# A change to a kernel

A Trainium2 kernel in Tile for eight cores. Each change is traced through the code before it is run; then its result is given, and at the end why.

## The reference

~~~python
import jax, jax.numpy as jnp
from jax import lax
import numpy as np
D_MODEL = 2048
BATCH = 1
SEQ = 256
DEPTH = 1
CHUNK = 64
Q_BLOCK = 128
MIX_WIDTH = D_MODEL
EPS = 1e-6
MLA_HEADS = 8
MLA_Q_LORA = 512
MLA_KV_LORA = 256
MLA_NOPE = 128
MLA_ROPE = 64
MLA_V = 128
ROPE_BASE = 10000.0
SB_HEADS = 8
SB_DIM = 64
FOX_HEADS = 8
FOX_DIM = 64
IN_SIZES = (MLA_Q_LORA, MLA_KV_LORA, MLA_ROPE, 3 * SB_HEADS * SB_DIM, 3 * FOX_HEADS * FOX_DIM, FOX_HEADS)
IN_WIDTH = MLA_Q_LORA + MLA_KV_LORA + MLA_ROPE + 3 * SB_HEADS * SB_DIM + 3 * FOX_HEADS * FOX_DIM + FOX_HEADS
OUT_SIZES = (MLA_HEADS * MLA_V, SB_HEADS * SB_DIM, FOX_HEADS * FOX_DIM)
D_FF = 4 * D_MODEL
kernel_name = 'hybrid_mla_stickbreak_fox_block'
def rms_norm(x, g):
    xf = x.astype(jnp.float32)
    y = xf * lax.rsqrt(jnp.mean(xf * xf, axis=-1, keepdims=True) + EPS)
    return (y * g.astype(jnp.float32)).astype(x.dtype)
def split_sizes(p, sizes):
    idx, acc = [], 0
    for s in sizes[:-1]:
        acc += s
        idx.append(acc)
    return jnp.split(p, idx, axis=-1)
def rope_tables(seq_len, dim):
    pos = jnp.arange(seq_len, dtype=jnp.float32)
    inv = ROPE_BASE ** (-jnp.arange(0, dim, 2, dtype=jnp.float32) / dim)
    ang = pos[:, None] * inv[None, :]
    return jnp.cos(ang), jnp.sin(ang)
def apply_rope(x, cos, sin):
    x1, x2 = jnp.split(x.astype(jnp.float32), 2, axis=-1)
    return jnp.concatenate([x1 * cos - x2 * sin, x2 * cos + x1 * sin], axis=-1).astype(x.dtype)
def head_rms_norm(o, g):
    B, S, H, d = o.shape
    return rms_norm(o, g.reshape(H, d)).reshape(B, S, H * d)
def mla_attention(q_nope, q_rope, k_nope, k_rope, v):
    S = q_nope.shape[1]
    scale = (MLA_NOPE + MLA_ROPE) ** -0.5
    outs = []
    for i in range(S // Q_BLOCK):
        q0, q1 = i * Q_BLOCK, (i + 1) * Q_BLOCK
        s = (jnp.einsum('bqhd,bkhd->bhqk', q_nope[:, q0:q1], k_nope[:, :q1])
             + jnp.einsum('bqhd,bkd->bhqk', q_rope[:, q0:q1], k_rope[:, :q1])).astype(jnp.float32) * scale
        t_pos = jnp.arange(q0, q1)[:, None]
        s_pos = jnp.arange(q1)[None, :]
        allowed = s_pos < (t_pos // CHUNK + 1) * CHUNK
        p = jax.nn.softmax(jnp.where(allowed, s, -jnp.inf), axis=-1)
        outs.append(jnp.einsum('bhqk,bkhd->bqhd', p.astype(v.dtype), v[:, :q1]))
    return jnp.concatenate(outs, axis=1)
def stick_breaking_attention(q, k, v):
    S, d = q.shape[1], q.shape[3]
    scale = d ** -0.5
    outs = []
    for i in range(S // Q_BLOCK):
        q0, q1 = i * Q_BLOCK, (i + 1) * Q_BLOCK
        z = jnp.einsum('bqhd,bkhd->bhqk', q[:, q0:q1], k[:, :q1]).astype(jnp.float32) * scale
        t_pos = jnp.arange(q0, q1)[:, None]
        s_pos = jnp.arange(q1)[None, :]
        strict = s_pos < t_pos
        log_keep = jnp.where(strict, jax.nn.log_sigmoid(-z), 0.0)
        log_stick = lax.cumsum(log_keep, axis=3, reverse=True) - log_keep
        a = jnp.where(strict, jnp.exp(jax.nn.log_sigmoid(z) + log_stick), 0.0)
        outs.append(jnp.einsum('bhqk,bkhd->bqhd', a.astype(v.dtype), v[:, :q1]))
    return jnp.concatenate(outs, axis=1)
def forgetting_attention(q, k, v, log_f):
    S, d = q.shape[1], q.shape[3]
    scale = d ** -0.5
    F = jnp.swapaxes(jnp.cumsum(log_f, axis=1), 1, 2)
    outs = []
    for i in range(S // Q_BLOCK):
        q0, q1 = i * Q_BLOCK, (i + 1) * Q_BLOCK
        s = jnp.einsum('bqhd,bkhd->bhqk', q[:, q0:q1], k[:, :q1]).astype(jnp.float32) * scale
        s = s + F[:, :, q0:q1, None] - F[:, :, None, :q1]
        t_pos = jnp.arange(q0, q1)[:, None]
        s_pos = jnp.arange(q1)[None, :]
        p = jax.nn.softmax(jnp.where(s_pos <= t_pos, s, -jnp.inf), axis=-1)
        outs.append(jnp.einsum('bhqk,bkhd->bqhd', p.astype(v.dtype), v[:, :q1]))
    return jnp.concatenate(outs, axis=1)
def setup_float32(seed: int = 0) -> dict:
    key = jax.random.key(0)
    ks = jax.random.split(key, 20)
    n = jax.random.normal
    f32 = jnp.float32
    L, D = DEPTH, D_MODEL
    return {
        'x': n(ks[0], (BATCH, SEQ, D), f32),
        'c': n(ks[1], (BATCH, D), f32),
        'w_ada': n(ks[2], (L, D, 6 * D), f32) * (0.5 * D ** -0.5),
        'b_ada': n(ks[3], (L, 6 * D), f32) * 0.01,
        'norm_mix': 1.0 + 0.02 * n(ks[4], (L, D), f32),
        'w_in': n(ks[5], (L, D, IN_WIDTH), f32) * D ** -0.5,
        'q_norm': 1.0 + 0.02 * n(ks[6], (L, MLA_Q_LORA), f32),
        'w_uq': n(ks[7], (L, MLA_Q_LORA, MLA_HEADS * (MLA_NOPE + MLA_ROPE)), f32) * MLA_Q_LORA ** -0.5,
        'kv_norm': 1.0 + 0.02 * n(ks[8], (L, MLA_KV_LORA), f32),
        'w_ukv': n(ks[9], (L, MLA_KV_LORA, MLA_HEADS * (MLA_NOPE + MLA_V)), f32) * MLA_KV_LORA ** -0.5,
        'b_forget': 0.1 * n(ks[10], (L, FOX_HEADS), f32),
        'out_norm': 1.0 + 0.02 * n(ks[11], (L, MIX_WIDTH), f32),
        'w_out': n(ks[12], (L, MIX_WIDTH, D), f32) * MIX_WIDTH ** -0.5,
        'norm_ffn': 1.0 + 0.02 * n(ks[13], (L, D), f32),
        'w_ff1': n(ks[14], (L, D, D_FF), f32) * D ** -0.5,
        'w_ff2': n(ks[15], (L, D_FF, D), f32) * D_FF ** -0.5,
        'final_norm': 1.0 + 0.02 * n(ks[16], (D,), f32),
    }
def reference_float32(x, c, w_ada, b_ada, norm_mix, w_in, q_norm, w_uq, kv_norm, w_ukv, b_forget,
              out_norm, w_out, norm_ffn, w_ff1, w_ff2, final_norm):
    B, S, _ = x.shape
    cos, sin = rope_tables(S, MLA_ROPE)
    c_act = jax.nn.silu(c)
    for l in range(DEPTH):
        mod = c_act @ w_ada[l] + b_ada[l]
        sh_a, sc_a, g_a, sh_m, sc_m, g_m = [m[:, None, :] for m in jnp.split(mod, 6, axis=-1)]
        h = rms_norm(x, norm_mix[l]) * (1.0 + sc_a) + sh_a
        p = h @ w_in[l]
        p_cq, p_ckv, p_kr, p_sb, p_fox, p_f = split_sizes(p, IN_SIZES)
        q = (rms_norm(p_cq, q_norm[l]) @ w_uq[l]).reshape(B, S, MLA_HEADS, MLA_NOPE + MLA_ROPE)
        kv = (rms_norm(p_ckv, kv_norm[l]) @ w_ukv[l]).reshape(B, S, MLA_HEADS, MLA_NOPE + MLA_V)
        q_nope = q[..., :MLA_NOPE]
        q_rope = apply_rope(q[..., MLA_NOPE:], cos[None, :, None, :], sin[None, :, None, :])
        k_nope, v_mla = kv[..., :MLA_NOPE], kv[..., MLA_NOPE:]
        k_rope = apply_rope(p_kr, cos[None], sin[None])
        o_mla = mla_attention(q_nope, q_rope, k_nope, k_rope, v_mla)
        q_sb, k_sb, v_sb = [t.reshape(B, S, SB_HEADS, SB_DIM) for t in jnp.split(p_sb, 3, axis=-1)]
        o_sb = stick_breaking_attention(q_sb, k_sb, v_sb)
        q_fx, k_fx, v_fx = [t.reshape(B, S, FOX_HEADS, FOX_DIM) for t in jnp.split(p_fox, 3, axis=-1)]
        log_f = jax.nn.log_sigmoid((p_f + b_forget[l]).astype(jnp.float32))
        o_fx = forgetting_attention(q_fx, k_fx, v_fx, log_f)
        g_mla, g_sb, g_fx = split_sizes(out_norm[l], OUT_SIZES)
        o = jnp.concatenate([head_rms_norm(o_mla, g_mla), head_rms_norm(o_sb, g_sb),
                             head_rms_norm(o_fx, g_fx)], axis=-1)
        x = x + g_a * (o @ w_out[l])
        h = rms_norm(x, norm_ffn[l]) * (1.0 + sc_m) + sh_m
        x = x + g_m * (jnp.square(jax.nn.relu(h @ w_ff1[l])) @ w_ff2[l])
    return rms_norm(x, final_norm)
_drawn_inputs = setup_float32
def setup_float32(seed=0):
    import zlib
    import numpy as np
    out = dict(_drawn_inputs(seed))
    spreads = {}
    factors = {'b_ada': 2.997,
     'norm_mix': 8.0,
     'q_norm': 8.0,
     'kv_norm': 8.0,
     'b_forget': 8.0,
     'out_norm': 21.845,
     'norm_ffn': 16.76,
     'final_norm': 24.563}
    for name, (base, spread) in spreads.items():
        noise = np.random.default_rng([zlib.crc32(name.encode()), seed]).standard_normal(out[name].shape)
        drawn = base * np.exp(spread * noise) if base else spread * noise
        out[name] = __import__('jax').numpy.asarray(drawn.astype(out[name].dtype))
    for name, factor in factors.items():
        out[name] = (out[name] * factor).astype(out[name].dtype)
    return out
def setup_inputs():
    return {k: jnp.asarray(v).astype(jnp.bfloat16) for k, v in setup_float32(0).items()}
def reference(**inputs):
    out = reference_float32(**{k: v.astype(jnp.float32) for k, v in inputs.items()})
    return jax.tree.map(lambda v: v.astype(jnp.bfloat16), out)
~~~

## The kernel

This version passes the check below. Parts that the changes do not touch are left out, as marked.

~~~python
from contextlib import ExitStack
import numpy as np
import concourse.bass as bass
import concourse.tile as tile
from concourse import mybir
CORES = ("core_a", "core_b", "hbm")
BF = mybir.dt.bfloat16
F16 = mybir.dt.float16
F32 = mybir.dt.float32
ACT = mybir.ActivationFunctionType
OP = mybir.AluOpType
AX = mybir.AxisListType
ET = mybir.EngineType
EPS = 1e-6
NEG = -1e30
def input_shard_spec():
    return {
        "w_uq": (None, None, CORES),
        "w_ukv": (None, None, CORES),
        "w_out": (None, None, CORES),
        "norm_mix": (None, CORES),
        "norm_ffn": (None, CORES),
        "w_ff1": (None, None, CORES),
        "w_ff2": (None, CORES, None),
        "final_norm": (CORES,),
        "b_forget": (None, CORES),
    }
def rope_table():
    pos = np.arange(256, dtype=np.float32)
    inv = np.float32(10000.0) ** (-np.arange(0, 64, 2, dtype=np.float32) / np.float32(64))
    ang = pos[:, None] * inv[None, :].astype(np.float32)
    c, s = np.cos(ang).T, np.sin(ang).T
    return np.concatenate([c, c, s, s], axis=0).astype(np.float16)
def gate_rows():
    m = np.zeros((8, 128), np.float16)
    m[np.arange(8), 120 + np.arange(8)] = 1.0
    return m
def kernel(tc: tile.TileContext, ins: dict, outs: list) -> None:
    nc = tc.nc
    out = outs[0]
    V, S, G, T = nc.vector, nc.scalar, nc.gpsimd, nc.tensor
    table = nc.inline_tensor(rope_table())
    gates = nc.inline_tensor(gate_rows())
    def mm(o, lhsT, rhs, start, stop):
        return T.matmul(o, lhsT, rhs, start=start, stop=stop, skip_group_check=True)
    with ExitStack() as late:
# ... lines 47 to 49 left out
        def sb(shape, dt, name):
            return sp.tile(shape, dt, name=name, tag=name)
        early = tc.sbuf_pool(name="early", bufs=1)
        ep = early.__enter__()
        def eb(shape, dt, name, tag=None, bufs=1):
            return ep.tile(shape, dt, name=name, tag=tag or name, bufs=bufs)
        def acc(name, shape=(128, 512), dt=F32):
            return pp.tile(list(shape), dt, name=name, tag="acc")
        def tmp(name, shape=(128, 512), dt=F32):
            return pp.tile(list(shape), dt, name=name, tag="tmp")
        S.preload_act_table_set("natural_log_exp_and_others")
        cb = sb([128, 16], BF, "cb")
        S.dma_start(out=cb[:], in_=ins["c"][0].rearrange("(p k) -> p k", k=16))
        wukv = sb([128, 2, 256], BF, "wukv")
        S.dma_start(out=wukv[:], in_=ins["w_ukv"][0].rearrange("(k p) n -> p k n", p=128))
# ... lines 65 to 69 left out
        def after(d, i):
            tc.add_manual_dep(d.ins, i.ins.name,
                              mybir.DependencyInfo(mybir.DependencyClass.Sync, mybir.DependencyReason.DATA),
                              reason="keeps the DMA queues free for an exchange")
        def ld(o, i, depth=4, hold=None):
            d = nc.sync.dma_start(out=o, in_=i)
            if len(chain) >= depth:
                after(d, chain[-depth])
            if hold is not None:
                after(d, hold)
            chain.append(d)
            return d
# ... lines 82 to 84 left out
        def ada_tile(blk):
            return eb([128, 16, 256], BF, f"wa{blk}", tag="wa", bufs=4)
        def ada_load(blk, k0=0, k1=16, step=4, **kw):
            for k in range(k0, k1, step):
                ld(wa[blk][:, k:min(k + step, k1), :], wada[:, k:min(k + step, k1), bass.ds(pid * 256 + blk * 2048, 256)], **kw)
# ... lines 90 to 94 left out
        S.dma_start(out=vr[0:2, :], in_=ins["norm_mix"][0].rearrange("(k p) -> k p", p=128))
# ... lines 96 to 110 left out
        wo = sb([128, 16, 256], BF, "wo")
        w1 = sb([128, 8, 2, 1024], BF, "w1")
        w1src = ins["w_ff1"][0].rearrange("(r j p) n -> p r j n", p=128, j=2)
        w2a = sb([128, 8, 1024], BF, "w2a")
        w2src = ins["w_ff2"][0].rearrange("(k p) n -> p k n", p=128)
        def w2_load(dst, n):
            for k in (0, 2, 4, 6):
                ld(dst[:, k:k + 2, (n % 2) * 512:(n % 2) * 512 + 512], w2src[:, k:k + 2, n * 512:(n + 1) * 512])
        def w3_load(j, hold):
            for r0 in (0, 4):
                ld(w3[:, j, r0:r0 + 4, :], win[:, j, r0:r0 + 4, bass.ds(pid * 384 + 832, 384)], hold=hold)
                hold = None
        def loads_attention(hold):
            ld(wuq[:, :, 0:192], ins["w_uq"][0].rearrange("(k p) n -> p k n", p=128), hold=hold)
            nc.sync.dma_start(out=cs[:], in_=table[:, :])
            wa[2] = ada_tile(2)
            ada_load(2, 0, 12)
        def wo_load(b, hold=None):
            if b:
                ld(wo[b * 64 - 64:b * 64, 8:16, :],
                   ins["w_out"][0, 512 + b * 512:1024 + b * 512, :].rearrange("(r p) n -> p r n", p=64), hold=hold)
                return
            for r0 in (0, 4):
                ld(wo[:, r0:r0 + 4, :], ins["w_out"][0, r0 * 128:r0 * 128 + 512, :].rearrange("(r p) n -> p r n", p=128))
        def loads_rest(hold):
            ada_load(2, 12, 16, hold=hold)
            wa[4] = ada_tile(4)
            ada_load(4)
            wo_load(0)
            wo_load(1)
            wo_load(2)
            wa[3] = ada_tile(3)
            ada_load(3, 0, 4)
        def w1_load(j, rs, hold=None):
            for r in rs:
                ld(w1[:, r, j, :], w1src[:, r, j, :], hold=hold)
                hold = None
        def loads_ffn(hold):
            w1_load(0, range(2, 8), hold)
            w1_load(1, range(8))
            w2_load(w2a, 0)
            w2_load(w2a, 1)
        def select(t, pat, base, mul, op, f):
            G.affine_select(out=t, in_=t, pattern=pat, compare_op=op, fill=f, base=base, channel_multiplier=mul)
        def const(shape, dt, name, fill, sel=()):
            t = sb(shape, dt, name)
            G.memset(t[:], fill)
            for a in sel:
                select(t[:], *a)
            return t
        a2s = sb([128, 8, 128], F16, "a2s")
        V.memset(a2s[:], 0.0)
        eps = sb([128, 1], F32, "eps")
        V.memset(eps[:], EPS)
        one1 = sb([128, 1], F32, "one1")
        V.memset(one1[:], 1.0)
        ones = sb([128, 128], BF, "ones")
        V.memset(ones[:], 1.0)
        ident = const([128, 128], BF, "ident", 1.0, [([[-1, 128]], 0, 1, OP.is_equal, 0.0)])
        ident16 = sb([128, 128], F16, "ident16")
        V.tensor_copy(ident16[:], ident[:])
        filler = a2s[:].rearrange("p s n -> p (s n)")[:, 0:256]
        ssx_all = sb([128, 8, 2], F32, "ssx_all")
# ... lines 174 to 178 left out
        oa_all = sb([128, 8, 256], BF, "oa_all")
        ss_all = sb([8, 2, 256], BF, "ss_all")
        rs_all = [sb([128, 8, 256], BF, f"rs_all{h}") for h in range(2)]
        ss3_all = [sb([128, 8, 3], F32, f"ss3_all{h}") for h in range(2)]
        yfin = [sb([128, 8, 258], BF, f"yfin{h}") for h in range(2)]
        y_all = [t[:, :, 0:257] for t in yfin]
        fin = [t[:, :, 0:256] for t in yfin]
        shm_all = sb([128, 8, 2], BF, "shm_all")
        shared = [shm_all, ssx_all, *h_all, pg, ssp_all, a2r, ob_all, oa_all, ss_all, *rs_all, *ss3_all, *yfin]
        with tc.collective(replica_groups=[list(range(8))], sems=24, shared_outs=[t[:] for t in shared]) as cc:
            sems = list(cc.sems)
            def send(dst, src, repeat=None, rearrange=None):
                sem = sems.pop(0)
                inc = cc.remote_dma_broadcast_einops(dst, src, remote_sem=sem, repeat=repeat, rearrange=rearrange)
                cc.wait_inc(sem, inc, acquire=[dst])
            GATHER = "R p f -> S p R f"
            SCATTER = "R p S f -> S p R f"
# ... lines 196 to 210 left out
            ce = sb([128, 16], F32, "ce")
            S.activation(ce[:], cb[:], ACT.Exp, scale=-1.0)
            V.tensor_scalar_add(ce[:], ce[:], 1.0)
            V.reciprocal(ce[:], ce[:])
            ca = sb([128, 16], F16, "ca")
            V.tensor_mul(ca[:], ce[:], cb[:])
            mps = acc("mps")
            def mod_steps(k0, k1):
                for k in range(k0, k1):
                    for j in range(4):
                        mm(mps[:, j:j + 1], wa[1 - j // 2][:, k, (j % 2) * 128:(j % 2) * 128 + 128], ca[:, k:k + 1],
                           k == 0 and j == 0, k == 15)
            mod_steps(0, 8)
            rx = sb([128, 2], F32, "rx")
            V.reduce_sum(rx[:], ssx_all[:].rearrange("p r t -> p t r"), axis=AX.X)
            S.activation(rx[:], rx[:], ACT.Ln, scale=1.0 / 2048, bias=eps[:])
            S.activation(rx[:], rx[:], ACT.Exp, scale=-0.5)
            S.dma_start(out=gr[0:4, :], in_=ins["q_norm"][0].rearrange("(k p) -> k p", p=128))
            S.dma_start(out=gr[4:6, :], in_=ins["kv_norm"][0].rearrange("(k p) -> k p", p=128))
# ... lines 230 to 237 left out
            for t in range(2):
                V.tensor_scalar(xs[:, t, :], xo[:, t, :], rx[:, t:t + 1], None, op0=OP.mult)
            xsp = tmp("xsp", (128, 1024), F16)
            for j in range(2):
                for t in range(2):
                    T.transpose(xsp[:, j * 256 + t * 128:j * 256 + (t + 1) * 128], xs[:, t, j * 128:(j + 1) * 128], ident16[:])
            xsT = sb([128, 2, 256], F16, "xsT")
            V.tensor_copy(xsT[:], xsp[:, 0:512].rearrange("p (j n) -> p j n", j=2))
            vtp = tmp("vtp", (128, 1024), BF)
            T.transpose(vtp[:, 0:14], vr[:], ident[0:14, 0:14])
            vc = sb([128, 14], F32, "vc")
            V.tensor_copy(vc[:], vtp[:, 0:14])
            def bcol(b):
                return vc[:, 2 + b:14:6]
# ... lines 252 to 261 left out
            def h_of(j):
                ho = sb([128, 256], F16, f"ho{j}")
                op = V.tensor_scalar(ho[:], xsT[:, j, :], modc[:, j:j + 1], modc[:, 2 + j:3 + j], op0=OP.mult, op1=OP.add)
                send(h_all[j][:], ho[:], repeat=GATHER)
                return op
            w3_load(0, h_of(0))
            w3_load(1, None)
            xop = tmp("xop", (128, 1024), BF)
            for j in range(2):
                for t in range(2):
                    T.transpose(xop[:, j * 256 + t * 128:j * 256 + (t + 1) * 128], xo[:, t, j * 128:(j + 1) * 128], ident[:])
            xoT = sb([128, 2, 256], F32, "xoT")
            V.tensor_copy(xoT[:], xop[:, 0:512].rearrange("p (j n) -> p j n", j=2))
# ... lines 275 to 283 left out
            G.memset(blk[64:128, 64:128], 1.0)
            ones8 = const([8, 128], BF, "ones8", 1.0)
            fones = const([128, 128], BF, "fones", 1.0)
            G.memset(fones[:, 0:64], 0.0)
# ... lines 288 to 294 left out
            vb = const([128, 4, 128], BF, "vb", 0.0)
            warm = tmp("warm")
            for i in range(15):
                mm(warm[:, 0:256], ident16[:], filler, i == 0, i == 14)
            KS = [(j, r) for j in range(2) for r in range(8)]
            pm = acc("pm")
            p3 = [acc(f"p3{i}") for i in range(3)]
            p3.append(tmp("p3b"))
            def pm_step(k):
                j, r = KS[k]
                mm(pm[:, 0:256], wm[:, j, r, :], h_all[j][:, r, :], k == 0, k == 15)
            def p3_step(k, i):
                j, r = KS[k]
                if i < 2:
                    mm(p3[i][:, 0:256], w3[:, j, r, i * 128:(i + 1) * 128], h_all[j][:, r, :], k == 0, k == 15)
                    return
                for t in range(2):
                    mm(p3[2 + t][:, 0:128], w3[:, j, r, 256:384], h_all[j][:, r, t * 128:(t + 1) * 128], k == 0, k == 15)
            for k in range(8):
                pm_step(k)
            vtg = tmp("vtg", (128, 1024), BF)
            T.transpose(vtg[:, 0:8], gr[:], ident[0:8, 0:8])
            gc = sb([128, 8], F32, "gc")
            V.tensor_copy(gc[:], vtg[:, 0:8])
# ... lines 319 to 333 left out
            for k in (4, 5, 6, 7, 8, 9):
                if k == 6:
                    sst = tmp("sst")
                    mm(sst[0:1, 0:256], ones[:, 0:1], sqp[:], True, True)
                    sso = sb([1, 2, 256], BF, "sso")
                    S.copy(sso[:, 0, :], sst[0:1, 0:256])
                    V.tensor_sub(sso[:, 1, :], sst[0:1, 0:256], sso[:, 0, :])
                    send(ssp_all[:], sso[:], repeat="R p a f -> S (R p) a f")
                for i in range(3):
                    p3_step(k, i)
            vtp2 = tmp("vtp2", (128, 1024), BF)
            T.transpose(vtp2[:, 0:4], vr2[:], ident[0:4, 0:4])
            vc2 = sb([128, 4], F32, "vc2")
            V.tensor_copy(vc2[:], vtp2[:, 0:4])
# ... lines 348 to 353 left out
            def put(eng, pid_e, i, half, t):
                src = p3[i][:, t * 128:(t + 1) * 128] if i < 2 else p3[2 + t][:, 0:128]
                rows = slice(64 * t, 64 * t + 64)
                dst = a2s[rows, bass.ds((pid_e * 6 + 2 * i + half) & 7, 1), :]
                op = (V.tensor_copy if eng is V else S.copy)(dst, src[64 * half:64 * half + 64, :].unsqueeze(1))
                for o, e, u in puts:
                    if e is not eng and u == t:
                        tc.declare_no_dep(op.ins, o.ins, reason="different slots")
                puts.append((op, eng, t))
                return op
# ... lines 364 to 373 left out
            TILES = ((0, 128), (128, 256))
            st = tmp("st")
            gt = acc("gt")
            rp = tmp("rp")
            kps = acc("kps")
            qps = acc("qps")
            vps = acc("vps")
            z = tmp("z")
            fs = tmp("fs")
            for t in range(2):
                mm(gt[:, t:t + 1], pg[:, 7, t * 128:(t + 1) * 128], gsel[:], t == 0, True)
# ... lines 385 to 389 left out
            rkb = sb([128, 256], F32, "rkb")
            S.activation(rkb[:], st[:, 256:512], ACT.Ln, scale=4096.0 / 256, bias=eps[:])
            S.activation(rkb[:], rkb[:], ACT.Exp, scale=-0.5)
            rk = sb([128, 256], F16, "rk")
            V.tensor_mul(rk[:], gt[:, 256:512], cs[:])
# ... lines 395 to 404 left out
            S.activation(fa[:], fx[:], ACT.Abs)
            S.activation(fa[:], fa[:], ACT.Exp, scale=-1.0)
            qnT = sb([128, 256], F16, "qnT")
            S.copy(qnT[:], qps[:, 0:256])
            S.activation(fa[:], fa[:], ACT.Ln, bias=one1[:])
            rkk = sb([128, 256], F16, "rkk")
            S.copy(rkk[:], st[:, 0:256])
            for t in range(2):
                for a in range(2):
# ... lines 414 to 416 left out
            rc = sb([128, 4], F32, "rc")
            S.activation(rc[:], gt[:, 8:12], ACT.Ln, scale=4096.0 / 256, bias=eps[:])
            S.activation(rc[:], rc[:], ACT.Exp, scale=-0.5)
            ms_ = tmp("msc")
            for t, (lo, n) in enumerate(TILES):
                mm(ms_[:, lo + n - 128:lo + n], ident[:], mchunk[:], t == 0, False)
            for t in range(2):
                mm(z[:, 256 * t:256 * t + 128], ident[:], mstrict[:], t == 0, False)
            for t, (lo, n) in enumerate(TILES):
                qs = slice(t * 128, (t + 1) * 128)
                mm(ms_[:, lo:lo + n], rq[:, qs], rkk[:, 0:n], False, False)
                mm(ms_[:, lo:lo + n], qnT[:, qs], knT[:, 0:n], False, True)
            def got(t, p, rows=slice(0, 128)):
                e = ((p + 2) >> 3, (p >> 2) + 1, (((p + 6) >> 3) & 1) + 2)[t % 3]
                return a2r[rows, bass.ds(e + 4 * (t // 3), 1), :].squeeze(1)
# ... lines 432 to 434 left out
            def kq(i, eng, p, parts=((0, 0), (0, 1), (1, 0), (1, 1))):
                for a, h in parts:
                    dst, t, c = ((k3, 3 * i + 1, 32.0), (q3, 3 * i, 16.0))[a]
                    eng.tensor_scalar(dst[i][:, h * 128:(h + 1) * 128], got(t, p, slice(64 * h, 64 * h + 64)), c, None,
                                      op0=OP.mult)
            lf = sb([128, 2], F32, "lf")
            V.scalar_tensor_tensor(out=lf[:], in0=fx[:], scalar=0.0, in1=fa[:], op0=OP.max, op1=OP.add)
            kq(0, V, pid_v, ((0, 0), (0, 1)))
            lfh = sb([128, 2, 2], F16, "lfh")
            V.tensor_copy(lfh[:, 0, :], lf[:])
            kq(0, V, pid_v, ((1, 0), (1, 1)))
            V.tensor_sub(lfh[:, 1, :], lf[:], lfh[:, 0, :])
            kq(1, G, pid_g)
            mm(z[:, 0:256], k3[0][0:64, 0:128], q3[0][0:64, :], False, False)
            mm(z[:, 256:384], k3[0][0:64, 128:256], q3[0][0:64, 128:256], False, False)
            for t, (lo, n) in enumerate(TILES):
                mm(fs[:, lo + n - 128:lo + n], ident[:], mcaus[:], t == 0, False)
            for i in range(2):
                f0, f1 = (lfh[:, i, t:t + 1].to_broadcast([128, 128]) for t in range(2))
                mm(fs[:, 0:128], f0, ptri[:, 0:128], False, False)
                mm(fs[:, 128:384], f0, ptri[:], False, False)
                mm(fs[:, 256:384], f1, ptri[:, 0:128], False, False)
            for t in range(2):
                for k in range(2):
                    mm(vps[:, t * 128:(t + 1) * 128], pg[:, 4 + k, t * 128:(t + 1) * 128], wukv[:, k, 128:256], k == 0 and t == 0, k == 1)
            qsc = sb([128, 2], F32, "qsc")
            V.tensor_scalar(qsc[:], rc[:, 0:4:2], float(4096 * 192.0 ** -0.5), None, op0=OP.mult)
            for i in range(2):
                G.tensor_copy(v3[i][:], got(3 * i + 2, pid_g))
            def sm_max(sc, scale, name):
                mx = sb([128, 2], F32, name + "mx")
                for t, (lo, n) in enumerate(TILES):
                    V.reduce_max(mx[:, t:t + 1], sc[:, lo:lo + n], axis=AX.X)
                if scale is None:
                    V.tensor_scalar(mx[:], mx[:], -1.0, None, op0=OP.mult)
                else:
                    V.scalar_tensor_tensor(out=mx[:], in0=mx[:], scalar=-1.0, in1=scale[:], op0=OP.mult, op1=OP.mult)
                return mx
            def sm_exp(sc, mx, scale, name):
                pb = sb([128, 384], BF, name + "pb")
                for t, (lo, n) in enumerate(TILES):
                    S.activation(pb[:, lo:lo + n], sc[:, lo:lo + n], ACT.Exp, bias=mx[:, t:t + 1],
                                 scale=1.0 if scale is None else scale[:, t:t + 1])
                return pb
            pts = tmp("pts", (128, 1024), BF)
            def sm_t(pb, lo, name):
                for i in range(3):
                    T.transpose(pts[:, lo + i * 128:lo + (i + 1) * 128], pb[:, i * 128:(i + 1) * 128], ident[:])
                pT = sb([128, 384], BF, name + "pT")
                V.tensor_copy(pT[:], pts[:, lo:lo + 384])
                return pT
            last_op = [None]
            def weigh(o, v, w, first, final):
                mm(o[:, 0:256], v(0), w[:, 0:256], first, False)
                mm(o[:, 128:256], v(1), w[:, 256:384], False, final)
            def head_sq(o, l, name):
                so = sb([128, 256], BF, name + "so")
                l2 = sb([128, 256], BF, name + "l2")
                if name == "m":
                    S.square(so[:], o[:, 0:256])
                S.activation(l2[:], l[:, 0:256], ACT.Square, scale=EPS ** 0.5)
                if name == "b":
                    S.square(so[:], o[:, 0:256])
                return so, l2
            def head_stat(o, so, l2, onesm):
                mm(o[:, 256:512], onesm[:], l2[:], False, False)
                mm(o[:, 256:512], onesm[:], so[:], False, True)
            def head_rsqrt(o, n, name, **kw):
                rn = sb([128, 256], F32, name + "rn")
                S.activation(rn[:], o[:, 256:512], ACT.Ln, scale=1.0 / n, **kw)
                return rn
            def head_norm(o, rn, gcol, name):
                S.activation(rn[:], rn[:], ACT.Exp, scale=-0.5)
                oT = sb([128, 256], BF, name + "oT")
                last_op[0] = V.scalar_tensor_tensor(out=oT[:], in0=o[:, 0:256], scalar=gcol, in1=rn[:], op0=OP.mult, op1=OP.mult)
                return oT
            mmx = sm_max(ms_, qsc, "m")
            vsc = sb([128, 4], F32, "vsc")
            V.tensor_scalar(vsc[:], rc[:], 64.0, None, op0=OP.mult)
            ze = sb([128, 384], F32, "ze")
            S.activation(ze[:], z[:, 0:384], ACT.Abs)
            mpb = sm_exp(ms_, mmx, qsc, "m")
            S.activation(ze[:], ze[:], ACT.Exp, scale=-1.0)
            S.activation(ze[:], ze[:], ACT.Ln, bias=one1[:])
            for t, (lo, n) in enumerate(TILES):
                mm(fs[:, lo:lo + n], q3[1][:, t * 128:(t + 1) * 128], k3[1][:, 0:n], False, True)
            vtok = acc("vtok", (128, 8, 64))
            for i in range(2):
                mm(vtok[:, 2 * i:2 * i + 2, :].rearrange("p t f -> p (t f)"), v3[i][:], ident16[:], i == 0, True)
            vm = sb([128, 2, 128], BF, "vm")
            for t in range(2):
                V.tensor_scalar(vm[:, t, :], vps[:, t * 128:(t + 1) * 128], vsc[:, 2 * t + 1:2 * t + 2], None, op0=OP.mult)
            fpb = sb([128, 384], BF, "fpb")
            def fpb_put(t):
                lo, n = TILES[t]
                S.activation(fpb[:, lo:lo + n], fs[:, lo:lo + n], ACT.Exp, bias=fmx[:, t:t + 1])
            mp2 = acc("mp2")
            def mod_cols(lo, w, mp2=mp2, k0=0, k1=16):
                for i in range(2):
                    for k in range(k0, k1):
                        mm(mp2[:, lo + i:lo + i + 1], w[:, k, i * 128:i * 128 + 128], ca[:, k:k + 1], False, k == 15)
            def busy(n, mp2=mp2, start=False):
                for i in range(n):
                    mm(mp2[:, 256:512], ident16[:], filler, start and i == 0, True)
            busy(1, start=True)
            mpT = sm_t(mpb, 0, "m")
            fmx = sm_max(fs, None, "f")
            def vb_put(i):
                V.tensor_scalar(vb[:, 2 * i:2 * i + 2, i * 64:i * 64 + 64], vtok[:, 2 * i:2 * i + 2, :], 64.0, None, op0=OP.mult)
            vb_put(0)
            spb = sb([128, 384], BF, "spb")
            V.scalar_tensor_tensor(out=spb[:], in0=z[:, 0:384], scalar=0.0, in1=ze[:], op0=OP.max, op1=OP.add)
            vb_put(1)
            busy(2)
            oa = acc("oa")
            ob = acc("ob")
            fsums = acc("fsums")
            busy(2)
            weigh(oa, lambda t: vm[:, t, :], mpT, True, True)
            weigh(ms_, lambda t: ones[:], mpT, True, True)
            sq_a = head_sq(oa, ms_, "m")
            fpb_put(0)
            fpb_put(1)
            mod_cols(2, wa[4], k1=8)
            head_stat(oa, *sq_a, ones)
            mm(z[:, 0:384], nrev[:], spb[:], False, False)
            mm(z[:, 128:256], nones[:], spb[:, 256:384], False, True)
            fpT = sm_t(fpb, 384, "f")
            rn_m = head_rsqrt(oa, 128, "m")
            ab = sb([128, 384], BF, "ab")
            S.activation(ab[:], z[:, 0:384], ACT.Exp)
            oaT = head_norm(oa, rn_m, vc2[:, 0:1], "m")
            send(oa_all[:], oaT[:], repeat=GATHER)
            ada_load(3, 4, 9, 5, hold=last_op[0])
            mod_cols(0, wa[2])
            weigh(fsums, lambda t: fones[:], fpT, True, True)
            weigh(ob, lambda t: vb[:, 2 + t, :], fpT, True, False)
            weigh(ob, lambda t: vb[:, t, :], ab, False, True)
            sq_b = head_sq(ob, fsums, "b")
            mod_cols(2, wa[4], k0=8)
            head_stat(ob, *sq_b, blk)
            ga = sb([128, 2], F32, "ga")
            V.tensor_add(ga[:], mp2[:, 0:2], bcol(2))
            am = sb([128, 2], F32, "am")
            V.scalar_tensor_tensor(out=am[:], in0=mp2[:, 2:4], scalar=1.0, in1=bcol(4), op0=OP.add, op1=OP.add)
            V.tensor_mul(am[:], am[:], vc2[:, 2:4])
            gaa = sb([128, 2], F32, "gaa")
            V.tensor_mul(gaa[:], ga[:], am[:])
            xoa = sb([128, 2, 256], F32, "xoa")
            for j in range(2):
                V.tensor_scalar(xoa[:, j, :], xoT[:, j, :], am[:, j:j + 1], None, op0=OP.mult)
            obT = head_norm(ob, head_rsqrt(ob, 64, "b", bias=epsb[:]), vc2[:, 1:2], "b")
            send(ob_all[:], obT[:], repeat=GATHER)
            ada_load(3, 9, 16, 4, hold=last_op[0])
            w1_load(0, range(1))
            for n in (0, 512):
                ld(w1[:, 1, 0, n:n + 512], w1src[:, 1, 0, n:n + 512])
            mp4 = tmp("mp4")
            busy(8, mp4, True)
            yj = [sb([128, 256], BF, f"yj{j}") for j in range(2)]
            shm = sb([128, 2], BF, "shm")
            xp = [acc(f"xp{j}") for j in range(2)]
            for j in range(2):
                for r in range(8):
                    mm(xp[j][:, 0:256], wo[:, r, j * 128:(j + 1) * 128], oa_all[:, r, :], r == 0, False)
            x2T = sb([128, 2, 256], F32, "x2T")
            sq2 = sb([128, 2, 256], BF, "sq2")
            x2h = sb([128, 2, 2, 256], BF, "x2h")
            x2 = sb([128, 2, 256], F32, "x2")
            def xp_b(j, rs):
                for r in rs:
                    mm(xp[j][:, 0:256], wo[:, 8 + r, j * 128:(j + 1) * 128], ob_all[:, r, :], False, r == 7)
            def y_of(j, lo=0, hi=256):
                V.scalar_tensor_tensor(out=yj[j][:, lo:hi], in0=xp[j][:, lo:hi], scalar=gaa[:, j:j + 1],
                                       in1=xoa[:, j, lo:hi], op0=OP.mult, op1=OP.add)
                send(y_all[j][:, :, lo:hi], yj[j][:, lo:hi], repeat=GATHER)
            def x2_of(j):
                V.scalar_tensor_tensor(out=x2T[:, j, :], in0=xp[j][:, 0:256], scalar=ga[:, j:j + 1], in1=xoT[:, j, :],
                                       op0=OP.mult, op1=OP.add)
                S.copy(x2h[:, 0, j, :], x2T[:, j, :])
                S.square(sq2[:, j, :], x2T[:, j, :])
            def x2_low(j):
                V.tensor_sub(x2h[:, 1, j, :], x2T[:, j, :], x2h[:, 0, j, :])
            xp_b(0, range(8))
            y_of(0, 0, 128)
            x2_of(0)
            y_of(0, 128, 256)
            mod_cols(0, wa[3], mp4, 0, 12)
            xp_b(1, range(3))
            mod_cols(0, wa[3], mp4, 12, 16)
            loads_ffn(V.tensor_add(shm[:], mp4[:, 0:2], bcol(3)))
            x2_low(0)
            send(shm_all[:], shm[:], repeat=GATHER)
            for i in range(2):
                G.tensor_copy(y_all[i][:, :, 256:257], shm_all[:, :, i:i + 1])
            xp_b(1, range(3, 8))
            y_of(1)
            x2p = acc("x2p")
            for t in range(2):
                for a in range(2):
                    mm(x2p[:, t * 128:(t + 1) * 128], x2h[:, a, 0, t * 128:(t + 1) * 128], ident[:], t + a == 0, a == 1)
            S.copy(x2[:, :, 0:128], x2p[:, 0:256].rearrange("p (t n) -> p t n", t=2))
            busy(3, mp4)
            x2_of(1)
            x2_low(1)
            early.__exit__(None, None, None)
            lp = late.enter_context(tc.sbuf_pool(name="late", bufs=1, reuse_waits="tile"))
            cur = [16448 + 8192]
            def lb(shape, dt, name, off=None):
                if off is None:
                    off = cur[0]
                    cur[0] += (int(np.prod(shape[1:])) * (4 if dt == F32 else 2) + 63) // 64 * 64
                return lp.tile(shape, dt, name=name, tag=name, offset=off)
            w2b = lb([128, 8, 1024], BF, "w2b", 0)
            wa[5] = lb([128, 16, 256], BF, "wa5", 16448)
            w2_load(w2b, 2)
            w2_load(w2b, 3)
            fnb = lb([128, 256], BF, "fnb")
            ld(fnb[:], ins["final_norm"][:].unsqueeze(0).to_broadcast([128, 256]))
            ada_load(5, 0, 8)
            ada_load(5, 8, 16)
            x3 = [lb([128, 256], F32, f"x3{h}") for h in range(2)]
            yf = [lb([128, 256], BF, f"yf{h}") for h in range(2)]
            j3 = [lb([128, 256], BF, f"j3{h}") for h in range(2)]
            uT = lb([128, 8, 256], BF, "uT")
            part = [lb([128, 8, 256], BF, f"part{h}") for h in range(2)]
            up = [(acc if f < 4 else tmp)(f"up{f}") for f in range(8)]
            def ff1(j, rs, fs_):
                for r in rs:
                    for f in fs_:
                        mm(up[f][:, 0:257], w1[:, r, j, f * 128:(f + 1) * 128], y_all[j][:, r, :], j + r == 0, (j, r) == (1, 7))
            F = range(8)
            for lo, hi in ((0, 128), (128, 257)):
                for r in range(2):
                    for f in F:
                        mm(up[f][:, lo:hi], w1[:, r, 0, f * 128:(f + 1) * 128], y_all[0][:, r, lo:hi], r + lo == 0, False)
            ssr = sb([1, 2, 256], BF, "ssr")
            for t in range(2):
                cols = slice(t * 128, (t + 1) * 128)
                for j in range(2):
                    mm(up[6 + t][0:1, 257:385], ones[:, 0:1], sq2[:, j, cols], False, j == 1)
                V.tensor_copy(ssr[:, 0, cols], up[6 + t][0:1, 257:385])
                V.tensor_sub(ssr[:, 1, cols], up[6 + t][0:1, 257:385], ssr[:, 0, cols])
            send(ss_all[:], ssr[:], repeat="R p a f -> S (R p) a f")
            for t in range(2):
                u = up[4 + t][:, 257:385]
                for a in range(2):
                    mm(u, x2h[:, a, 1, t * 128:(t + 1) * 128], ident[:], False, a == 1)
                S.copy(x2[:, t, 128:256], u)
            ff1(0, range(2, 8), F)
            rfb = sb([128, 2, 128], F32, "rfb")
            for i in range(2):
                for a in range(2):
                    mm(up[4 + i][:, 257:385], ones8[:], ss_all[:, a, i * 128:(i + 1) * 128], False, a == 1)
            for i in range(2):
                S.activation(rfb[:, i, :], up[4 + i][:, 257:385], ACT.Ln, scale=1.0 / 2048, bias=eps[:])
            S.activation(rfb[:], rfb[:], ACT.Exp, scale=-0.5)
            rfb = rfb[:].rearrange("p i n -> p (i n)")
            ff1(1, range(4), F)
            bf = sb([128, 8], F32, "bf")
            uts = {}
            uts_ = [lb([128, 256], F32, f"ut{i}") for i in range(8)]
            def square(f):
                u = uts[f][:]
                if f in (0, 2, 4):
                    G.tensor_mul(uT[:, f, :], u, u)
                elif f in (3, 6):
                    S.square(uT[:, f, :], u)
                else:
                    V.tensor_mul(uT[:, f, :], u, u)
            for f in range(8):
                ff1(1, range(4, 8), [f])
                ut = uts_[f % 4]
                V.tensor_mul(ut[:], up[f][:, 0:256], rfb)
                V.tensor_copy(bf[:, f:f + 1], up[f][:, 256:257])
                uts[f] = uts_[4 + f % 4]
                S.activation(uts[f][:], ut[:], ACT.Relu, bias=bf[:, f:f + 1])
                if f > 1:
                    square(f - 2)
            square(6)
            square(7)
            gmb = uts_[0]
            def ff2_rows(n):
                w, c = (w2a, w2b)[n // 2], (n % 2) * 512
                fp = acc(f"fp0{n}")
                for k in range(8):
                    mm(fp[:], uT[:, k, 0:128], w[:, k, c:c + 512], k == 0, k == 7)
                src = fp[:].rearrange("p (s n) -> p s n", s=2)
                V.tensor_copy(part[0][:, 2 * n:2 * n + 1, :], src[:, 0:1, :])
                S.copy(part[0][:, 2 * n + 1:2 * n + 2, :], src[:, 1:2, :])
            PIECES = (slice(0, 64), slice(64, 128), slice(128, 208), slice(208, 256))
            def ff2_cols(q, halves=(0, 1)):
                cols = PIECES[q]
                for half in halves:
                    fp = (acc, tmp)[half](f"fp1{q}{half}", (128, 4, 128))
                    fp = fp[:, 0:4, 0:cols.stop - cols.start]
                    for k in range(8):
                        mm(fp, uT[:, k, 128:256], (w2a, w2b)[half][:, k, :].rearrange("p (d n) -> p d n", d=4)[:, :, cols],
                           k == 0, k == 7)
                    (S.copy if half else V.tensor_copy)(part[1][:, 4 * half:4 * half + 4, cols], fp)
            ss3 = [sb([128, 3], F32, f"ss3{h}") for h in range(2)]
            def finish_x(h, rd, cols, i):
                V.tensor_mul(x3[h][:, cols], rd, gmb[:, cols])
                V.tensor_add(x3[h][:, cols], x3[h][:, cols], x2[:, h, cols])
                if i == 2:
                    V.scalar_tensor_tensor(out=j3[h][:, cols], in0=x3[h][:, cols], scalar=1.0, in1=x3[h][:, cols], op0=OP.mult,
                                           op1=OP.mult, accum_out=ss3[h][:, i:i + 1])
                else:
                    S.activation(j3[h][:, cols], x3[h][:, cols], ACT.Square, accum_out=ss3[h][:, i:i + 1])
                V.tensor_mul(yf[h][:, cols], x3[h][:, cols], fnb[:, cols])
            def s3_of(h):
                s3 = sb([128, 1], F32, f"s3{h}")
                V.reduce_sum(s3[:], ss3_all[h][:], axis=AX.XY)
                S.activation(s3[:], s3[:], ACT.Ln, scale=1.0 / 2048, bias=eps[:])
                S.activation(s3[:], s3[:], ACT.Exp, scale=-0.5)
                return s3
            def scale_out(h, r0, r1, s3, q, eng=V):
                if eng is S:
                    S.mul(part[h][:, r0:r1, :], fin[h][:, r0:r1, :], s3[:])
                else:
                    V.tensor_scalar(part[h][:, r0:r1, :], fin[h][:, r0:r1, :], s3[:], None, op0=OP.mult)
                q.dma_start(out=out[0, h * 128:(h + 1) * 128, r0 * 256:r1 * 256],
                            in_=part[h][:, r0:r1, :].rearrange("p r n -> p (r n)"))
            for n in range(4):
                ff2_rows(n)
            send(rs_all[0][:], part[0][:], rearrange=SCATTER)
            ff2_cols(0)
            ff2_cols(1)
            send(rs_all[1][:, :, 0:128], part[1][:, :, 0:128], rearrange=SCATTER)
            rd0 = uts_[5]
            V.reduce_sum(rd0[:], rs_all[0][:].rearrange("p r f -> p f r"), axis=AX.X)
            gmp = acc("gmp")
            for i in range(2):
                for k in range(16):
                    mm(gmp[:, i:i + 1], wa[5][:, k, i * 128:i * 128 + 128], ca[:, k:k + 1], i + k == 0, k == 15)
            gmc = sb([128, 2], F16, "gmc")
            for i in range(2):
                S.activation(gmc[:, i:i + 1], gmp[:, i:i + 1], ACT.Identity, bias=vc[:, 7 + 6 * i:8 + 6 * i])
            rd1 = uts_[6]
            V.reduce_sum(rd1[:, 0:128], rs_all[1][:, :, 0:128].rearrange("p r f -> p f r"), axis=AX.X)
            ff2_cols(2, (0,))
            for i in range(2):
                mm(gmp[:, 256 + i * 128:384 + i * 128], gmc[:, i:i + 1].to_broadcast([128, 128]), ident16[:], False, True)
            S.copy(gmb[:], gmp[:, 256:512])
            ff2_cols(2, (1,))
            send(rs_all[1][:, :, 128:208], part[1][:, :, 128:208], rearrange=SCATTER)
            V.memset(ss3[0][:, 1:3], 0.0)
            finish_x(0, rd0[:], slice(0, 256), 0)
            send(ss3_all[0][:], ss3[0][:], repeat=GATHER)
            send(fin[0][:, :, 0:128], yf[0][:, 0:128], repeat=GATHER)
            ff2_cols(3)
            send(rs_all[1][:, :, 208:256], part[1][:, :, 208:256], rearrange=SCATTER)
            send(fin[0][:, :, 128:256], yf[0][:, 128:256], repeat=GATHER)
            finish_x(1, rd1[:, 0:128], slice(0, 128), 0)
            send(fin[1][:, :, 0:128], yf[1][:, 0:128], repeat=GATHER)
            def finish_last(i, cols):
                rd = (acc, tmp, acc)[i](f"rd1{i}")
                for r in range(8):
                    mm(rd[:, cols], ident[:], rs_all[1][:, r, cols], r == 0, r == 7)
                finish_x(1, rd[:, cols], cols, i)
            s30 = s3_of(0)
            finish_last(1, slice(128, 208))
            send(fin[1][:, :, 128:208], yf[1][:, 128:208], repeat=GATHER)
            finish_last(2, slice(208, 256))
            send(ss3_all[1][:], ss3[1][:], repeat=GATHER)
            send(fin[1][:, :, 208:256], yf[1][:, 208:256], repeat=GATHER)
            for r0, r1, eng in ((0, 1, S), (1, 3, V), (3, 5, S), (5, 8, V)):
                scale_out(0, r0, r1, s30, nc.sync, eng)
            s31 = s3_of(1)
            for i, (r0, r1) in enumerate(((0, 1), (1, 3), (3, 5), (5, 7), (7, 8))):
                scale_out(1, r0, r1, s31, nc.sync if i % 2 else S)
~~~

## The check

Each version is built for the chip and then run in the instruction-level simulator with its race detector on. The run must end, and the outputs must be finite and agree with the reference within bounds. A version can fail by a data race, a semaphore race, a deadlock, NaN or inf, wrong values, a read of memory that it has not written, or a refusal by the build. The simulator fills memory that was never written with NaN and refuses most reads of bytes that still belong to an earlier tile. Tile gives a tile its slot at its first write; tiles of one tag take their slots in the order in which the code first writes them, while other ready work may be reordered; a deadlock over slots is found when the kernel is built.

## Change 1, to the kernel above

~~~diff
--- before.py
+++ after.py
@@ -629,12 +629,14 @@
                 G.tensor_copy(y_all[i][:, :, 256:257], shm_all[:, :, i:i + 1])
             xp_b(1, range(3, 8))
             y_of(1)
-            x2p = acc("x2p")
-            for t in range(2):
-                for a in range(2):
-                    mm(x2p[:, t * 128:(t + 1) * 128], x2h[:, a, 0, t * 128:(t + 1) * 128], ident[:], t + a == 0, a == 1)
-            S.copy(x2[:, :, 0:128], x2p[:, 0:256].rearrange("p (t n) -> p t n", t=2))
-            busy(3, mp4)
+            up = [(acc if f < 4 else tmp)(f"up{f}") for f in range(8)]
+            def x2_back(j):
+                for t in range(2):
+                    u = up[4 + t][:, 257:385]
+                    for a in range(2):
+                        mm(u, x2h[:, a, j, t * 128:(t + 1) * 128], ident[:], j + a == 0, a == 1)
+                    S.copy(x2[:, t, j * 128:(j + 1) * 128], u)
+            x2_back(0)
             x2_of(1)
             x2_low(1)
             early.__exit__(None, None, None)
@@ -658,16 +660,17 @@
             j3 = [lb([128, 256], BF, f"j3{h}") for h in range(2)]
             uT = lb([128, 8, 256], BF, "uT")
             part = [lb([128, 8, 256], BF, f"part{h}") for h in range(2)]
-            up = [(acc if f < 4 else tmp)(f"up{f}") for f in range(8)]
             def ff1(j, rs, fs_):
                 for r in rs:
                     for f in fs_:
                         mm(up[f][:, 0:257], w1[:, r, j, f * 128:(f + 1) * 128], y_all[j][:, r, :], j + r == 0, (j, r) == (1, 7))
             F = range(8)
             for lo, hi in ((0, 128), (128, 257)):
-                for r in range(2):
-                    for f in F:
-                        mm(up[f][:, lo:hi], w1[:, r, 0, f * 128:(f + 1) * 128], y_all[0][:, r, lo:hi], r + lo == 0, False)
+                for fs_ in ((0, 1, 2, 4, 5, 6, 7), (3,)):
+                    for r in range(2):
+                        for f in fs_:
+                            mm(up[f][:, lo:hi], w1[:, r, 0, f * 128:(f + 1) * 128], y_all[0][:, r, lo:hi],
+                               r + lo == 0 and f not in (4, 5), False)
             ssr = sb([1, 2, 256], BF, "ssr")
             for t in range(2):
                 cols = slice(t * 128, (t + 1) * 128)
@@ -676,11 +679,7 @@
                 V.tensor_copy(ssr[:, 0, cols], up[6 + t][0:1, 257:385])
                 V.tensor_sub(ssr[:, 1, cols], up[6 + t][0:1, 257:385], ssr[:, 0, cols])
             send(ss_all[:], ssr[:], repeat="R p a f -> S (R p) a f")
-            for t in range(2):
-                u = up[4 + t][:, 257:385]
-                for a in range(2):
-                    mm(u, x2h[:, a, 1, t * 128:(t + 1) * 128], ident[:], False, a == 1)
-                S.copy(x2[:, t, 128:256], u)
+            x2_back(1)
             ff1(0, range(2, 8), F)
             rfb = sb([128, 2, 128], F32, "rfb")
             for i in range(2):
~~~

### Trace

1. The hunks, in order.
 - Hunk 1: the `acc` tile `x2p`, its four transposing matmuls, its one `S.copy` and `busy(3, mp4)` go. `up` is declared earlier. A new `x2_back(j)` writes `up[4 + t][:, 257:385]` with start flag `j + a == 0` and copies it to `x2[:, t, j*128:(j+1)*128]`. `x2_back(0)` is called before `x2_of(1)`.
 - Hunk 2: the later `up` declaration goes. The first ff1 loop now visits f in the order 0,1,2,4,5,6,7 and then 3. Its start flag is `r + lo == 0 and f not in (4, 5)`.
 - Hunk 3: the inline block that transposed the j=1 half becomes `x2_back(1)`.

2. Slots, tag `tmp`. Is there a circular wait for up4 to up7? The first writes are now up4 and up5 in `x2_back(0)`, then up6 and up7 in ff1, so the order within the tag is still 4,5,6,7. The older `tmp` tiles are `fs`, `z`, `msc`, `pts` and `mp4`. The first four have their last uses in the attention part. `mp4` is last read by `V.tensor_add(shm[:], mp4[:, 0:2], bcol(3))`, whose inputs come from matmuls already issued. With `busy(3, mp4)` gone, nothing touches `mp4` after that. The number of buffers is in lines left out, but the eight `up` tiles were all live together before, four per tag, and still are.

3. Slots, tag `acc`. The new sequence is xp0, xp1, up0, up1, up2, up3. While `x2_of(1)` is pending, xp1 is held. Its readers are `y_of(1)` and `x2_of(1)`, which wait on `xp_b(1, range(3, 8))`, issued earlier on TensorE. The last tile, up3, is first written after f=7, so a wait for xp1 there depends only on VectorE work that needs no `up0..3`. xp0's last readers, `y_of(0, ...)` and `x2_of(0)`, are earlier still. No cycle appears.

4. Operands of `x2_back(0)`. `x2h[:, 0, 0, :]` is written by `S.copy` in `x2_of(0)`, and `x2h[:, 1, 0, :]` by `x2_low(0)`. Both precede the call. The lhsT is [128,128] bf16 and `ident` is [128,128] bf16. The output is 128 fp32 columns, 257 to 384, bytes 1028 to 1539 of a 2048-byte bank. It is legal, and it stays within the [128,512] tile. `up[4]` and `up[5]` are different tiles and so different banks.

5. Does dropping the start flag for f=4,5 leave stale bits under columns 0:257? In `x2_back(0)`, t=0: a=0 has start = (0+0==0) = True into up4, and a=1 has start False. At t=1 the same happens in up5. The Trainium skill's PSUM page says that a first_mm matmul clears the bits of the whole 2 KiB bank on every quadrant it writes, and M=128 covers all four. So in up4 columns 0:257 are clear and columns 257:385 become set. Then ff1 lo=0, r=0, f=4 has no start and overwrites 0:128; r=1 adds. At lo=128, r=0 overwrites 128:257, and r=1 adds. For f in 0,1,2,3,6,7 the start falls at lo=0, r=0. The u sums are right.

6. Would a start at f=4 have erased the x2 half before its copy? No start is issued there, and only bits would have been cleared anyway. `S.copy(x2[:, t, 0:128], u)` reads up4 at 257:385, and the next TensorE write to that bank is a tracked same-tile access, which Tile serializes by bank. No collision follows.

7. `x2_back(1)`, by hand. t=0, a=0: start = (1+0==0) = False, into `up[4][:, 257:385]`. What are the bits there? They were set by `x2_back(0)`. Between the two calls, the writes to up4 are ff1 at 0:128 and 128:257, all without start because `f not in (4, 5)`. The `ssr` matmuls go to `up[6 + t]`, other banks. `S.copy` does not change bits, and stop=True on the a=1 matmul has no effect on them either, by the same PSUM page. So a=0 adds the high part of the j=1 half onto what is stored, and a=1 adds the low part.

8. What is stored there is the token-major j=0 half, left by `x2_back(0)`. The copy therefore puts x2(j=0) + x2(j=1) in `x2[:, t, 128:256]`, where x2(j=1) is wanted. t=1 repeats this in up5. In the earlier version the j=0 half went to `x2p`, and up4's start at r+lo==0 left 257:385 clear, so the j=1 write overwrote.

9. A neighbouring case: the `rfb` matmuls also write `up[4 + i][:, 257:385]` without start, over set bits, and did so before the change. They add x2 values of a few units to a sum of squares over 2048 elements. With x2 near 6.6 that sum is about 2048·43 = 88,000, so the disturbance is about 1e-4 relative and cannot matter; this explains how the earlier code stayed within bounds. Adding both halves now raises it only by a factor near 1.4.

10. Does the x2 error reach the output by enough? `finish_x` adds `x2[:, h, cols]` to `rd * gmb`, and columns 128:256 are used on every core. `out_norm` carries a factor 21.8 and the gate is about 0.3, so x2 is about 6.6. The feed-forward term, with norm_ffn near 16.76 and relu squared, is roughly 375·0.3, about 110. Half of all output columns thus take an error of order 6.6 against about 110, several percent in rms. In columns where the g_m gate is small, x2 dominates and the error is of the size of the value itself. The sums of squares `ss3` are also disturbed, slightly. All values stay finite.

11. Remaining reads. Before `x2_back(1)`, `x2h[:, :, 1, :]` is written by `x2_of(1)` and `x2_low(1)`. `x2` is filled in all four blocks: j=0 and j=1 for each t. The early-pool exit concerns SBUF only and `up` lies in PSUM, so moving its declaration above the exit changes nothing there. No semaphore or send moves.

12. Weighing. Slots, operand legality and the cleared bits under ff1 all hold. One fault is certain on every schedule: `x2_back(1)` accumulates onto the j=0 half, because columns 257:385 of up4 and up5 still have their bits set. Nothing detects this as an error. The forecast is finite, wrong values in half the columns; the remaining doubt is the width of the bounds.

Verdict before the run: it gives wrong values (chance of passing: 6 in 100).

### Result

The version gave wrong values.

~~~text
AssertionError: relative error 4.226722e-02 > 2e-2
assert 0.042267222454436995 < 0.02
~~~

## Trying a fix

Steps 7 and 8 found it: `x2_back(1)` adds onto the j=0 half in `up[4 + t][:, 257:385]`, giving 4.226722e-02 against 2e-2. The j=1 half needs clear columns without a start. Step 9's `rfb` makes the same slip and moves as well.

~~~diff
--- before.py
+++ after.py
@@ -633,5 +633,5 @@
             def x2_back(j):
                 for t in range(2):
-                    u = up[4 + t][:, 257:385]
+                    u = up[4 - 4 * j + t][:, 257:385]
                     for a in range(2):
                         mm(u, x2h[:, a, j, t * 128:(t + 1) * 128], ident[:], j + a == 0, a == 1)
@@ -685,7 +685,7 @@
             for i in range(2):
                 for a in range(2):
-                    mm(up[4 + i][:, 257:385], ones8[:], ss_all[:, a, i * 128:(i + 1) * 128], False, a == 1)
+                    mm(up[2 + i][:, 257:385], ones8[:], ss_all[:, a, i * 128:(i + 1) * 128], False, a == 1)
             for i in range(2):
-                S.activation(rfb[:, i, :], up[4 + i][:, 257:385], ACT.Ln, scale=1.0 / 2048, bias=eps[:])
+                S.activation(rfb[:, i, :], up[2 + i][:, 257:385], ACT.Ln, scale=1.0 / 2048, bias=eps[:])
             S.activation(rfb[:], rfb[:], ACT.Exp, scale=-0.5)
             rfb = rfb[:].rearrange("p i n -> p (i n)")
~~~

The starts of f=0 to 3 clear their banks, and ff1 then writes only columns 0:257. So 257:385 is clear in `up[0]` and `up[1]` for the j=1 half, and in `up[2]` and `up[3]` for `rfb`; each first matmul overwrites and the second adds. No start is added and no tile grows. The risk is TensorE order against those starts, the same reliance that the earlier version had on `up[4]`, so it weighs little. Chance of passing: 92 in 100.

The patched version passed the check.

The pass confirms that clear columns end the doubled half of x2: a cure, though the patched version was not run on a chip. It keeps the early `up` and the dropped `x2p`. ff1's next write to `up[0]` now waits for `x2_back(1)`'s copy, where before the one to `up[4]` did. The `rfb` move was not tested alone, and the failing bound does not show that it was needed.

## Why change 1 failed

The deciding rule is on the PSUM page of the Trainium skill: without first_mm a matmul adds where the bit is set and overwrites where it is clear. Before the change the j=0 half went to `x2p`, and ff1's start on f=4, 5 left 257:385 clear for the j=1 half. The changed loop drops that start, so nothing clears the bits again. By that page a chip would add the same way.

The trace in hindsight. The forecast was right. Steps 7 and 8 decided it. One false step: step 2 says "The older `tmp` tiles are `fs`, `z`, `msc`, `pts` and `mp4`", but `warm`, `xsp`, `vtp`, `xop`, `p3b`, `vtg`, `sst`, `vtp2`, `st` and `rp` carry that tag too. Step 2's slot count rests on left-out lines; steps 9 and 10 rest on guessed magnitudes. The result settles the bound: the error did exceed it. The second fault of step 9, `rfb` adding onto leftover x2, stood in the passing kernel, likely hidden by its small size. The patched version lacks it: `rfb` now uses `up[2 + i]`, where 257:385 is clear because ff1's starts on f=2, 3 cleared those banks and nothing else writes there before.

To carry over. When a start flag is dropped or a second group is put on the same PSUM columns, list for each start-less matmul which earlier write set the bits there and which start last cleared that bank on the quadrants that the matmul writes.
